# A change to a kernel

A Trainium2 kernel in raw Bass. Each change is traced through the code before it is run; then its result is given, and at the end why.

## The inputs

From the reference program:

~~~python
D_MODEL = 1024
BATCH = 1
SEQ = 256
DEPTH = 2
DEC_BATCH = 8
DEC_SEQ = 4
PAST_LEN = 2048
PAGE_SIZE = 128
N_A_LAYERS = DEPTH // 2
N_B_LAYERS = DEPTH - N_A_LAYERS
N_DENSE = (DEPTH + 1) // 2
N_MOE = DEPTH // 2
CONV_WIDTH = 31
N_HEADS = 16
HEAD_DIM = 64
N_KV_HEADS = 4
GROUP = N_HEADS // N_KV_HEADS
BLOCK = 64
TOP_N = 16
WINDOW = 512
CMP_HIDDEN = 2 * HEAD_DIM
FORCE_SCORE = 1e4
Q_BLOCK = 32
N_BUCKETS = 32
MAX_EXACT = N_BUCKETS // 2
MAX_DISTANCE = 128
D_FF = 2816
N_EXPERTS = 8
TOP_K_EXPERTS = 2
D_FF_EXPERT = 2816
KV_SLOTS = 6
PAGED_SLOTS = 4
EPS = 1e-6
NEG = -1e30
TINY = 1e-30
kernel_name = "yoco_conformer_conv_nsa_decoder_step"
~~~

The reference program's inputs, by name, type and shape:

~~~text
x_prompt: float32 [1, 256, 1024]
x_sample: float32 [8, 4, 1024]
cache_kv: float32 [160, 128, 4, 4, 64]
state_win_kv: float32 [8, 512, 2, 4, 64]
state_conv: float32 [1, 8, 30, 1024]
page_table: int32 [8, 16]
norm_mix: float32 [2, 1024]
norm_ffn: float32 [2, 1024]
norm_kv: float32 [1024]
norm_final: float32 [1024]
conv_w_pw1: float32 [1, 1024, 2048]
conv_b_pw1: float32 [1, 2048]
conv_w_dw: float32 [1, 31, 1024]
conv_b_dw: float32 [1, 1024]
conv_ln_g: float32 [1, 1024]
conv_ln_b: float32 [1, 1024]
conv_w_pw2: float32 [1, 1024, 1024]
conv_b_pw2: float32 [1, 1024]
w_kv: float32 [1024, 1536]
cmp_pos: float32 [2, 64, 64]
cmp_w1: float32 [2, 4096, 128]
cmp_w2: float32 [2, 128, 64]
nsa_w_in: float32 [1, 1024, 1072]
nsa_w_out: float32 [1, 1024, 1024]
rel_bias: float32 [32, 16]
ffn_w_gate: float32 [1, 1024, 2816]
ffn_w_up: float32 [1, 1024, 2816]
ffn_w_down: float32 [1, 2816, 1024]
moe_w_router: float32 [1, 1024, 8]
moe_w_gate: float32 [1, 8, 1024, 2816]
moe_w_up: float32 [1, 8, 1024, 2816]
moe_w_down: float32 [1, 8, 2816, 1024]
~~~

## The kernel

This version passes the check below. Parts that the changes do not touch are left out, as marked.

~~~python
import math
from contextlib import ExitStack
import numpy as np
import concourse.bass as bass
from concourse import mybir
F32 = mybir.dt.float32
I32 = mybir.dt.int32
ALU = mybir.AluOpType
ACT = mybir.ActivationFunctionType
AXX = mybir.AxisListType.X
P = 128
D = 1024
KD = D // P
# ... lines 14 to 17 left out
PAST, PAGE, NPG, NPHYS = 2048, 128, 16, 160
CW = 31
NH, HD, NKV, G = 16, 64, 4, 4
KVC = NKV * HD
# ... lines 22 to 25 left out
NBK = 32
DFF, FC = 2816, 22
NE = 8
GC = 3 * NH
EPS, NEG, TINY, FORCE = 1e-6, -1e30, 1e-30, 1e4
PAIRS = NB // 2
# ... lines 32 to 37 stand in the diff
    nf = np.maximum(n, 1).astype(np.float32)
    large = 16 + (np.log(nf / 16) / math.log(128 / 16) * 16).astype(np.int32)
    return np.where(n < 16, n, np.minimum(large, NBK - 1))
def constants():
    c = {}
    c["ident"] = np.eye(P)
# ... lines 44 to 93 left out
def build(nc, a, out):
    ctx = ExitStack()
    with ctx:
        sem_names = {}
        def sem(name):
            if name not in sem_names:
                sem_names[name] = ctx.enter_context(nc.semaphore(name))
            return sem_names[name]
        base0 = ctx.enter_context(nc.sbuf_tensor("arena", [P, ARENA // 4], F32))
        cursor = [0]
# ... lines 104 to 112 left out
        def take(*shape, parts=P):
            off = cursor[0]
            cursor[0] += int(np.prod(shape))
            return view(off, *shape, parts=parts)
        ring = take(RING, SLOT)
# ... lines 118 to 122 left out
        ident = take(P)
# ... lines 124 to 163 left out
        cursor[0] = R1 + HD * P
# ... lines 165 to 168 left out
        cursor[0] = R1 + 2 * 32 * P
# ... lines 170 to 178 left out
        cursor[0] = CC
# ... lines 180 to 198 left out
        before = take(P)
        flip = take(P)
        earl8 = take(64)
        erow = take(NE)
        assert cursor[0] * 4 <= ARENA
        C1 = CC - 2900
        cursor[0] = C1
# ... lines 206 to 238 left out
        cursor[0] = VHI
# ... lines 240 to 248 left out
        sp = take(2, 4)
# ... lines 250 to 272 left out
        XeT = take(KD, P)
        He = take(FC, P)
        Ye = take(D)
        ee = take(2, 2, P)
# ... lines 277 to 280 left out
        lg = take(3, NE)
        pe8 = take(3, NE)
        rk8 = take(3, NE)
        m8 = take(3, 8)
        mk8 = take(3, NE)
        comb = take(3, NE)
        pfx = take(3, NE)
        far = take(2, 3, NE)
        pick = take(3, 2, NE)
        rid = take(3, 2)
        wgt = take(3, 2)
# ... lines 292 to 302 stand in the diff
        assert top_l0 + D <= C1
        sizes = dict(l0=top_l0, cmp=top_cmp, pa=top_pa, moe=top_moe)
        assert max(sizes.values()) * 4 <= ARENA, (sizes, ARENA // 4)
        ps = ctx.enter_context(nc.psum_tensor("ps", [P, 8, 512], F32))
        xg_dram = nc.dram_tensor("xg_scratch", [(3 * NE + 2) * P, D], F32, kind="Internal").ap()
        yg_dram = nc.dram_tensor("yg_scratch", [3 * NE * P, D], F32, kind="Internal").ap()
# ... lines 309 to 344 left out
        NPRE = len(plan)
        full = [sem(f"ring_full{s}") for s in range(RING)]
        counts, need = [0] * RING, []
# ... lines 348 to 351 left out
        per = [len(range(s, 33, RING)) for s in range(RING)]
        M0 = -(-NPRE // RING) * RING
        START = dict(pw1=0, ffn=8, down=30, kv=41, win=47, wout=51)
        assert START["wout"] + 4 == NPRE
        slot_used = sem("slot_used")
# ... lines 357 to 374 left out
        def shifted(src):
            row, rest = list(src.ap[0]), [list(x) for x in src.ap[1:]]
# ... lines 377 to 381 left out
        def kv_unit(eng, page, pr, u):
# ... lines 383 to 396 left out
            if kt < 4:
                for n, pg in enumerate(pages):
                    row = base0[:, k0 + n * KVC:k0 + (n + 1) * KVC]
# ... lines 400 to 408 left out
        def _(sp):
            def weights(g0, g1):
                for g in range(g0, g1):
                    if g >= RING:
                        sp.wait_ge(slot_used, g - RING + 1)
                    s = g % RING
                    for dst, src in plan[g](ring[:, s, :]):
                        sp.dma_start(dst, src).then_inc(full[s], 16)
            def page(at):
                return sp.value_load(pagesI[0:1, bass.ds(at, 1) if not isinstance(at, int) else slice(at, at + 1)],
                                     min_val=0, max_val=NPHYS - 1)
            sp.dma_start(pagesI, a["page_table"].rearrange("b n -> (b n)").unsqueeze(0)).then_inc(sem("pt_in"), 16)
            for t, (t0, n) in enumerate(TILES):
                src = a["x_prompt"][0, t0:t0 + n] if t < 2 else a["x_sample"].rearrange("b t d -> (b t) d")
                sp.dma_start(xnat[0:n, t, :], src).then_inc(sem("in_x"), 16)
            for j in range(2):
                sp.dma_start(scn[:, j, :], a["state_conv"][0, 4 * j:4 * j + 4].rearrange("b r d -> (b r) d"))\
                   .then_inc(sem("in_x"), 16)
            weights(0, 8)
            sp.wait_ge(sem("pt_in"), 16)
            pages = [page(NPG + n) for n in range(NPG)]
            sp.wait_ge(slot_used, 8)
            for n in range(NPG):
                cmp_page(sp, "cmp_inB", pageB, n, pages[n])
            with sp.Fori(1, NB // 2, 1) as j:
                for h, (name, dst) in enumerate([("cmp_inA", pageA), ("cmp_inB", pageB)]):
                    pages = [page(j * (2 * NPG) + (h * NPG + n)) for n in range(NPG)]
                    sp.wait_ge(sem("cmp_used"), j * 2 + (h - 1))
                    for n, pg in enumerate(pages):
                        cmp_page(sp, name, dst, n, pg)
            sp.wait_ge(sem("cmp_used"), NB - 1)
            for j in range(4):
                sp.dma_start(pw2w[:, j], a["conv_w_pw2"][0][:, j * 256:(j + 1) * 256].rearrange("(k p) n -> p k n", p=P))\
                  .then_inc(sem("pw2_in"), 16)
            sp.wait_ge(sem("cmp_used"), NB)
            weights(8, START["wout"])
            sp.wait_ge(sem("xg_zero"), 26 * 16)
            sp.wait_ge(sem("y_put"), 16 * 16)
            for pr in range(PAIRS):
                for u in range(0, 10, 2):
                    kv_unit(sp, page, pr, u)
            for j in range(2):
                sp.wait_ge(sem("s_unit"), 5 * (PAIRS - 1) + 4 + j)
                weights(START["wout"] + j, START["wout"] + j + 1)
# ... lines 453 to 459 stand in the diff
                    if k < 22:
                        w = a["moe_w_up" if k % 2 else "moe_w_gate"][0]
                        c0 = (k // 2) * 256
                        src = w[bass.ds(e, 1), :, c0:c0 + 256].rearrange("e (k p) n -> p (e k) n", p=P)
                        dst = slot.rearrange("p (k n) -> p k n", k=KD)
                    else:
                        r0 = (k - 22) * 2 * P
                        src = a["moe_w_down"][0][bass.ds(e, 1), r0:r0 + 2 * P, :].rearrange(
# ... lines 468 to 473 stand in the diff
            over = sp.value_load(flag[0:1, 0:1], min_val=0, max_val=1)
            with sp.If(over):
                with sp.Fori(1, 3, 1) as r:
                    with sp.Fori(0, NE, 1) as e:
                        experts(e, r * NE + e)
            for t, (t0, n) in enumerate(TILES):
                sp.wait_ge(sem("y_ready"), t + 1)
                dst = out["y_prompt"][0, t0:t0 + n] if t < 2 else out["y_sample"].rearrange("b t d -> (b t) d")
                sp.dma_start(dst, hN[0:n, t, :]).then_inc(sem("y_stored"), 16)
            sp.wait_ge(sem("y_stored"), 48)
        @block.gpsimd
        def _(gp):
            def page(at):
                return gp.value_load(pagesI[0:1, bass.ds(at, 1) if not isinstance(at, int) else slice(at, at + 1)],
                                     min_val=0, max_val=NPHYS - 1)
            gp.wait_ge(sem("pt_in"), 16)
            gp.wait_ge(sem("x_mm"), KD)
            pages = [page(n) for n in range(NPG)]
            for n, pg in enumerate(pages):
                cmp_page(gp, "cmp_in0", pageA, n, pg)
            gp.wait_ge(sem("pw1_ev"), 4)
            accS = acc[:, :, TP:T].rearrange("p c (b t) -> p c b t", b=NB)
            prod = tprod.rearrange("p c (b t) -> p c b t", b=NB)
            def per_channel(c0):
                return vec[:, c0:c0 + KD].unsqueeze(2).unsqueeze(3).to_broadcast([P, KD, NB, TS])
            nc.gpsimd.tensor_tensor(accS, fullS[:, :, :, 0:TS], per_channel(TAP), ALU.mult).then_inc(sem("tail_acc"), 1)
            gp.wait_ge(sem("tail_acc"), 1)
            nc.gpsimd.tensor_tensor(accS, accS, per_channel(BDW), ALU.add).then_inc(sem("tail_acc"), 1)
            for w in range(1, CW):
                gp.wait_ge(sem("tail_acc"), w + 1)
                nc.gpsimd.tensor_tensor(prod, fullS[:, :, :, w:w + TS], per_channel(TAP + 8 * w), ALU.mult)\
                  .then_inc(sem("tail_prod"), 1)
                gp.wait_ge(sem("tail_prod"), w)
                nc.gpsimd.tensor_tensor(accS, accS, prod, ALU.add).then_inc(sem("tail_acc"), 1)
            gp.wait_ge(sem("cmp_used"), NB)
            nc.gpsimd.tensor_copy(tail.rearrange("p c (b r) -> p c b r", b=NB), fullS[:, :, :, TS:])\
              .then_inc(sem("tail_ready"), 1)
            gp.wait_ge(sem("convout_ready"), 3)
            gp.dma_start(out["conv_prompt"][0, 0], convo[0:30, 0, :]).then_inc(sem("stored"), 16)
            for j in range(2):
                gp.dma_start(out["conv_sample"][0, 4 * j:4 * j + 4].rearrange("b r d -> (b r) d"),
                             convo[0:120, 1 + j, :]).then_inc(sem("stored"), 16)
            gp.wait_ge(sem("stored"), 48)
            nc.gpsimd.memset(zero, 0.0).then_inc(sem("zero_made"), 1)
            gp.wait_ge(sem("zero_made"), 1)
            for b in range(3 * NE + 2):
                gp.dma_start(xg_dram[b * P:(b + 1) * P, :], zero).then_inc(sem("xg_zero"), 16)
            gp.wait_ge(sem("xg_zero"), 26 * 16)
            gp.wait_ge(sem("y_put"), 16 * 16)
            for pr in range(PAIRS):
                for u in range(1, 10, 2):
                    kv_unit(gp, page, pr, u)
            gp.wait_ge(sem("wout_done"), 1)
            gain = a["norm_final"]
            gp.dma_start(gam, bass.AP(tensor=gain.tensor, offset=gain.offset, ap=[[0, P], [1, D]])).then_inc(sem("gam_in"), 16)
            gp.wait_ge(sem("xg_zero"), 26 * 16)
            gp.wait_ge(sem("rid_ready"), 1)
            for t, (t0, n) in enumerate(TILES):
                gp.wait_ge(sem("xr_ev"), t + 1)
                for j in range(2):
                    gp.indirect_dma_start(out=xg_dram[:, :],
                                          out_offset=bass.IndirectOffsetOnAxis(ap=ridI[0:n, 2 * t + j:2 * t + j + 1], axis=0),
                                          in_=Xn[0:n, t, :], in_offset=None).then_inc(sem("xg_out"), 16)
            gp.wait_ge(sem("y_all"), 1)
            for t, (t0, n) in enumerate(TILES):
                for j in range(2):
                    gp.indirect_dma_start(out=Gs[0:n, t, j, :], out_offset=None, in_=yg_dram[:, :],
                                          in_offset=bass.IndirectOffsetOnAxis(ap=ridI[0:n, 2 * t + j:2 * t + j + 1], axis=0))\
                      .then_inc(sem(f"g_in{t}"), 16)
        @block.scalar
        def _(act):
            sc = nc.scalar
            link = Link(act, "act_chain")
            act.dma_start(ident, a["ident"]).then_inc(sem("in_ident"), 16)
# ... lines 548 to 550 left out
            for v, r0, n in rows:
                src = v.rearrange("(n p) -> n p", p=P) if len(v.shape) == 1 else v.rearrange("a (n p) -> (a n) p", p=P)
                act.dma_start(vrow[r0:r0 + n, 0, :], src).then_inc(sem("in_vec"), 16)
# ... lines 554 to 577 left out
            for u in range(4):
                act.wait_ge(slot_used, START["pw1"] + 2 * u + 2)
# ... lines 580 to 586 left out
            def hidden_out(b):
                act.wait_ge(sem("cmp_used"), b + 1)
                bk = 2 * (b % 2)
                sc.activation(hid, ps[:, bk:bk + 2, 0:P], ACT.Copy).then_inc(sem("hid_ev"), 1)
# ... lines 591 to 597 left out
            def blocks_out(b):
                act.wait_ge(sem("co_mm"), b + 1)
                sc.activation(kcT[:, :, b, :], ps[:, 5, 0:2 * NBLK].rearrange("p (a b) -> p a b", a=2), ACT.Copy)
                sc.activation(vc[:, b, :], ps[0:NBLK, 5, 256:256 + KVC], ACT.Copy).then_inc(sem("co_ev"), 1)
# ... lines 602 to 609 left out
            sc.activation(pbias, ps[:, 5, 254:256], ACT.Copy).then_inc(sem("pb_ready"), 1)
# ... lines 611 to 613 left out
            for b in range(1, NB - 1):
                hidden_out(b)
                if b == NB - 2:
                    act.wait_ge(sem("ln_sum"), 1)
                    sc.activation(rstd, ps[:, 6, 0:T], ACT.Copy, scale=1.0 / D).then_inc(sem("ln_mean"), 1)
# ... lines 619 to 649 left out
            def tails_out(j):
                act.wait_ge(sem("convo_mm"), j + 1)
                n, bk = (30 if j == 0 else 120), (2, 6, 2)[j]
                sc.activation(convo[0:n, j, :], ps[0:n, bk:bk + 2, :].rearrange("p a b -> p (a b)"), ACT.Copy)\
# ... lines 654 to 658 left out
            for u in range(11):
                act.wait_ge(slot_used, START["ffn"] + 2 * u + 2)
                if u >= 2:
                    act.wait_ge(sem("ffn_ev"), u - 1)
                bk = 4 * (u % 2)
                sc.activation(e0[:, u % 2], ps[:, bk:bk + 2, 0:T], ACT.Silu).then_inc(sem("ffn_exp"), 1)
            act.wait_ge(sem("zero_made"), 1)
            for b in range(NE, 3 * NE):
                act.dma_start(yg_dram[b * P:(b + 1) * P, :], zero).then_inc(sem("y_put"), 16)
            norm(2)
            act.wait_ge(sem("toe_mm"), 1)
            sc.activation(toe, ps[0:NH, 3, 0:TOE], ACT.Copy).then_inc(sem("toe_ev"), 1)
            act.wait_ge(sem("toe_ev"), 1)
            act.dma_start(toe_dram, toe).then_inc(sem("toe_out"), 16)
            act.wait_ge(sem("toe_out"), 16)
            skew = bass.AP(tensor=toe_dram.tensor, offset=0, ap=[[1, P], [TOE, NH], [1, 2 * P]])
            act.wait_ge(sem("stored"), 48)
            act.dma_start(Tflip, skew).then_inc(sem("toe_in"), 16)
            for j in range(6):
                act.wait_ge(slot_used, START["kv"] + j + 1)
                bk = 4 * (j % 2)
                sc.activation(kv[:, 0:2, j * KVC:(j + 1) * KVC], ps[:, bk:bk + 2, 0:KVC], ACT.Copy)
                for r in range(4):
                    c0 = j * KVC + r * HD
                    ins = sc.activation(kv[0:TSN, 2, c0:c0 + HD], ps[32 * r:32 * r + 32, bk + 2, 0:HD], ACT.Copy)
# ... lines 684 to 694 left out
            for s in range(2):
                act.wait_ge(sem("kt_mm"), s + 1)
                sc.activation(KT[:, s], ps[:, 4 + 2 * s:6 + 2 * s, 0:T], ACT.Copy).then_inc(sem("kt_ev"), 1)
# ... lines 698 to 702 left out
            for j in range(4):
                act.wait_ge(slot_used, START["win"] + j + 1)
# ... lines 705 to 718 left out
            sc.activation(part, ps[:, 0, 0:P], ACT.Copy).then_inc(sem("pch_ready"), 1)
            act.wait_ge(sem("pcmp_used"), 2)
            sc.activation(chid, ps[:, 1, 0:16], ACT.Silu, bias=pbias[:, 0:1])
            sc.activation(chidV, ps[:, 1, 16:32].rearrange("p (k n) -> p k n", k=NKV).unsqueeze(2).to_broadcast([P, NKV, NH, 4]),
                          ACT.Silu, bias=pbias[:, 1:2]).then_inc(sem("pch_ready"), 1)
# ... lines 724 to 734 left out
            def pa_turned(i):
                w, nk = i % 2, P * (i % 2 + 1)
                act.wait_ge(sem("pa_tr"), i + 2)
                sc.activation(PTp[:, w].rearrange("p (q i) c -> p q (i c)", q=2)[:, :, 0:2 * nk],
                              ps[:, 4:6, 0:2 * nk], ACT.Copy).then_inc(sem("pa_pt"), 1)
# ... lines 740 to 746 left out
            sc.activation(PTc, ps[0:64, 6, 0:2 * P].rearrange("p (a b) -> p a b", a=2), ACT.Copy).then_inc(sem("pa_pt"), 1)
# ... lines 748 to 791 left out
            for t, (t0, n) in enumerate(TILES):
                act.wait_ge(sem("hn_mm"), t + 1)
                bk = 2 * (t % 2)
                sc.activation(hN[0:n, t, :], ps[0:n, bk:bk + 2, :].rearrange("p a b -> p (a b)"), ACT.Copy)\
                  .then_inc(sem("hn_ev"), 1)
            def rows_in(n):
                act.wait_ge(sem("xt_mm"), n)
                sc.activation(XeT, ps[:, 0:2, :].rearrange("p a (b c) -> p (a b) c", c=P), ACT.Copy).then_inc(sem("xe_ev"), 1)
            def next_rows(n):
                act.dma_start(XeN, xg_dram[bass.ds(n * P, P), :] if not isinstance(n, int) else xg_dram[n * P:(n + 1) * P, :])\
                   .then_inc(sem("xe_in"), 16)
            act.wait_ge(sem("xg_out"), 6 * 16)
            next_rows(0)
            rows_in(1)
            next_rows(1)
            def experts(turn):
                for u in range(11):
                    v = turn * 11 + u
                    act.wait_ge(slot_used, turn * EPAD + (M0 + 2 * u + 2))
                    act.wait_ge(sem("gu_ev"), v + 1)
                    sc.activation(ee[:, u % 2], ps[:, 2 + u % 2, 0:2 * P], ACT.Silu).then_inc(sem("gu_exp"), 1)
# ... lines 813 to 832 stand in the diff
                sc.activation(Gs[0:n, t, 0, :], hN[0:n, t, :], ACT.Square, accum_out=ssq[0:n, t:t + 1])\
                  .then_inc(sem("fin_sq"), 1)
                act.wait_ge(sem("fin_sq"), t + 1)
                sc.activation(ssq[0:n, t:t + 1], ssq[0:n, t:t + 1], ACT.Sqrt, scale=1.0 / D, bias=eps[0:n, :])\
                  .then_inc(sem("fin_root"), 1)
# ... lines 838 to 840 left out
        def _(dve):
# ... lines 842 to 848 left out
            for c in range(KD):
                dve.wait_ge(sem("x_mm"), c + 1)
                link(v.tensor_copy(hT[:, c, :], ps[:, 1 + c % 4, 0:T]))
                v.tensor_tensor(acc[:, c, :], hT[:, c, :], hT[:, c, :], ALU.mult)\
# ... lines 853 to 857 left out
            def norm_tail(n):
                dve.wait_ge(sem("norm_root"), n + 1)
                link(v.reciprocal(rstd, rstd))
                for c in range(KD):
                    col = NORM[n] + c
                    v.scalar_tensor_tensor(out=xnT[:, c, :], in0=hT[:, c, :], scalar=vec[:, col:col + 1],
                                           in1=rstd, op0=ALU.mult, op1=ALU.mult).then_inc(sem("norm_out"), 1)
            def norm(n, sq):
                for c in (slice(0, KD // 2), slice(KD // 2, KD)):
                    v.tensor_tensor(sq[:, c, :], hT[:, c, :], hT[:, c, :], ALU.mult).then_inc(sem("norm_sq"), 1)
# ... lines 868 to 910 left out
            for c in halves:
                link(v.tensor_tensor(acc[:, c, :], acc[:, c, :], every, ALU.subtract))
                v.tensor_tensor(sqc[:, c, :], acc[:, c, :], acc[:, c, :], ALU.mult).then_inc(sem("ln_centred"), 1)
            dve.wait_ge(sem("ln_root"), 1)
            link(v.reciprocal(rstd, rstd))
            for c in halves:
                v.tensor_tensor(acc[:, c, :], acc[:, c, :], every, ALU.mult).then_inc(sem("ln_hat"), 1)
# ... lines 918 to 926 left out
            for u in range(11):
                dve.wait_ge(sem("ffn_exp"), u + 1)
                e, bk = e0[:, u % 2], 4 * (u % 2)
                v.tensor_tensor(Hf[:, 2 * u:2 * u + 2, :], e, ps[:, bk + 2:bk + 4, 0:T], ALU.mult)\
                 .then_inc(sem("ffn_ev"), 1)
            dve.wait_ge(slot_used, START["down"] + 11)
            link(v.tensor_tensor(hT, hT, ps[:, :, 0:T], ALU.add))
            dve.wait_ge(sem("in_att"), 25 * 16)
            v.memset(rel33[NBK:NBK + 1, :], NEG)
            v.tensor_tensor(RB.rearrange("p (b h t) -> p b h t", b=2, h=NH),
                            rel4.unsqueeze(1).unsqueeze(3).to_broadcast([P, 2, NH, 4]),
                            ownt.unsqueeze(1).unsqueeze(1).to_broadcast([P, 2, NH, 4]), ALU.mult)\
             .then_inc(sem("rb_ready"), 1)
            norm(2, acc)
            dve.wait_ge(sem("stored"), 48)
            for c in range(KD):
                ins = v.scalar_tensor_tensor(out=xnQ[:, c, :], in0=hT[:, c, :], scalar=vec[:, MIX1 + c:MIX1 + c + 1],
                                             in1=rstd, op0=ALU.mult, op1=ALU.mult)
            ins.then_inc(sem("xq_ready"), 1)
            for kvi in range(2):
# ... lines 947 to 953 stand in the diff
            link(v.tensor_scalar(mneg, maskc, -1.0, -NEG, ALU.add, ALU.mult))
            link(v.tensor_tensor(biasc, ps[:, 4, 0:8 * NH].rearrange("p (a b c) -> p a b c", a=2, b=4),
                                 mneg.unsqueeze(3).to_broadcast([P, 2, 4, NH]), ALU.add))
            v.memset(Qbd, 0.0).then_inc(sem("prep1"), 1)
            dve.wait_ge(sem("prep1"), 1)
            dve.wait_ge(sem("q_ev"), 4)
            qv = QT[:, :, TP:T].rearrange("p (a g) (b t) -> p a g b t", a=2, b=NB)
            for q in range(2):
                for pr in range(2):
                    s = slice(64 * q, 64 * q + 64)
# ... lines 964 to 966 left out
            for pr in range(PAIRS):
                dve.wait_ge(sem("gs_mm"), PAIRS)
                tmp = small[:, 16:64].rearrange("p (h b) -> p h b", h=NH)
                link(v.tensor_tensor(tmp, ps[:, 6, pr * GC:(pr + 1) * GC].rearrange("p (h b) -> p h b", h=NH),
                                     rowh.unsqueeze(2).to_broadcast([P, NH, 3]), ALU.mult))
                link(v.tensor_reduce(gateS[:, pr, :], tmp.rearrange("p h b -> p b h"), AXX, ALU.add))
# ... lines 973 to 981 left out
            def blocks_in():
# ... lines 983 to 986 left out
                v.tensor_tensor(Pc, Pc, mc.unsqueeze(3).to_broadcast([P, 2, NH, 4]), ALU.subtract)                 .then_inc(sem("pa_max"), 1)
            def blocks_out():
# ... lines 989 to 994 left out
                v.tensor_tensor(Pc, Pc, cs.unsqueeze(3).to_broadcast([P, 2, NH, 4]), ALU.mult).then_inc(sem("pa_p"), 1)
# ... lines 996 to 1000 left out
            def back(i):
# ... lines 1002 to 1006 left out
                gate = gateP[:, qt, :].rearrange("p (a q g n) -> p a q g n", a=2, q=2, n=3)[:, pr, :, g, 1:3]
                each = sp[:, w, :].rearrange("p (q b) -> p q b", q=2)
                link(v.tensor_tensor(each, each, gate, ALU.mult))
                v.tensor_tensor(Sp[:, w, :, :, 0:nk], Sp[:, w, :, :, 0:nk],
                                each.unsqueeze(3).to_broadcast([P, 2, 2, nk]), ALU.mult).then_inc(sem("pa_p"), 1)
# ... lines 1012 to 1030 left out
            def blocks(pr):
# ... lines 1032 to 1034 left out
                v.tensor_reduce(sm[:, 0:1], x, AXX, ALU.max, negate=True).then_inc(sem("sc_max"), 1)
# ... lines 1036 to 1038 left out
                v.tensor_scalar(Pcs, x, sm[:, 1:2], None, ALU.mult).then_inc(sem("pc_ready"), 1)
                dve.wait_ge(sem("pc_ready"), 2 * pr + 1)
                v.tensor_scalar(x, Pcs, gateS[:, pr, 0:1], None, ALU.mult).then_inc(sem("pc_ready"), 1)
# ... lines 1042 to 1053 left out
            for pr in range(PAIRS):
                sel = selb[:, pr % 2, :]
                for kt in range(4):
                    dve.wait_ge(sem("s_unit"), 5 * pr + kt + 1)
                    bk = 4 + kt % 2
                    v.scalar_tensor_tensor(out=Sx[:, kt * 512:(kt + 1) * 512].rearrange("p (b l) -> p b l", b=8),
                                           in0=ps[:, bk, :].rearrange("p (b l) -> p b l", b=8), scalar=b31,
                                           in1=sel[:, 8 * kt:8 * kt + 8].unsqueeze(2).to_broadcast([P, 8, BLOCK]),
                                           op0=ALU.add, op1=ALU.add).then_inc(sem("s_ev"), 1)
# ... lines 1063 to 1066 left out
                v.tensor_tensor(Sx[:, NS:NS + 4], Sx[:, NS:NS + 4], maskw, ALU.add).then_inc(sem("s_ev"), 1)
# ... lines 1068 to 1077 left out
                v.tensor_reduce(sm[:, 4:5], smx[:, 5:7], AXX, ALU.max, negate=True).then_inc(sem("s_max"), 1)
# ... lines 1079 to 1104 left out
            for j in range(4):
                dve.wait_ge(slot_used, START["wout"] + j + 1)
                ins = v.tensor_tensor(hT[:, 2 * j:2 * j + 2, :], hT[:, 2 * j:2 * j + 2, :], ps[:, 2 * j:2 * j + 2, 0:T],
                                      ALU.add)
            ins.then_inc(sem("wout_done"), 1)
            dve.wait_ge(sem("wout_done"), 1)
            norm(3, sqM)
# ... lines 1112 to 1116 left out
            v.tensor_reduce(m8[:, :, 0:1], lg, AXX, ALU.max, negate=True).then_inc(sem("rt_max"), 1)
            si, sj = lg.unsqueeze(3).to_broadcast([P, 3, NE, NE]), lg.unsqueeze(2).to_broadcast([P, 3, NE, NE])
            link(v.tensor_tensor(rkB, sj, si, ALU.is_equal))
            for t in range(3):
                ins = v.tensor_tensor(rkB[:, t], rkB[:, t], earl8.rearrange("p (a b) -> p a b", a=NE), ALU.mult)
            v.tensor_tensor(rkA, sj, si, ALU.is_gt)
            link(v.memset(small[:, 6:7], 0.0))
            link(v.tensor_tensor(rkA, rkA, rkB, ALU.add))
            link(v.tensor_reduce(rk8, rkA, AXX, ALU.add))
            v.tensor_scalar(mk8, rk8, 2.0, None, ALU.is_lt).then_inc(sem("mk_ready"), 1)
            dve.wait_ge(sem("mk_ready"), 1)
            link(v.memset(pfx, 0.0))
# ... lines 1129 to 1139 stand in the diff
            link(ins)
            gath = rkA.rearrange("p t a b -> p t (a b)")[:, :, 0:2 * NE].rearrange("p t (j e) -> p t j e", j=2)
# ... lines 1142 to 1147 stand in the diff
            link(v.reciprocal(m8[:, :, 1:2], m8[:, :, 1:2]))
# ... lines 1149 to 1157 stand in the diff
                    dve.wait_ge(sem("gu_exp"), g + 1)
                    x, bk = ee[:, u % 2], 2 + u % 2
                    if u == 0:
                        dve.wait_ge(slot_used, turn * EPAD + M0)
# ... lines 1162 to 1169 stand in the diff
                with dve.Fori(1, 3, 1) as r:
                    with dve.Fori(0, NE, 1) as e:
                        turn = r * NE + e
                        experts(e, turn)
            fin = Link(dve, "final_chain")
            dve.wait_ge(sem("gam_in"), 16)
            for t, (t0, n) in enumerate(TILES):
                dve.wait_ge(sem(f"g_in{t}"), 32)
                for j in range(2):
                    ins = v.scalar_tensor_tensor(out=hN[0:n, t, :], in0=Gs[0:n, t, j, :], scalar=wgt[0:n, t, j:j + 1],
                                                 in1=hN[0:n, t, :], op0=ALU.mult, op1=ALU.add)
# ... lines 1181 to 1183 left out
            for t, (t0, n) in enumerate(TILES):
                dve.wait_ge(sem("fin_root"), t + 1)
                fin(v.reciprocal(ssq[0:n, t:t + 1], ssq[0:n, t:t + 1]))
                v.scalar_tensor_tensor(out=hN[0:n, t, :], in0=hN[0:n, t, :], scalar=ssq[0:n, t:t + 1], in1=gam[0:n, :],
                                       op0=ALU.mult, op1=ALU.mult).then_inc(sem("y_ready"), 1)
        @block.tensor
        def _(pe):
            mm, tr = nc.tensor.matmul, nc.tensor.transpose
# ... lines 1192 to 1206 left out
            tr(ps[:, 7, 256:380], vrow[0:124, 2, :], ident[0:124, 0:124]).then_inc(sem("vec_mm"), 1)
# ... lines 1208 to 1226 left out
            def slot(g):
                s, n = need[g]
                pe.wait_ge(full[s], n)
                return ring[:, s, :]
            def cols_view(s):
                return s.rearrange("p (k n) -> p k n", k=KD)
# ... lines 1233 to 1237 left out
            def gated(name, g0, units, first, second):
                for u in range(units):
# ... lines 1240 to 1242 left out
                    for j, off in enumerate((first, second)):
# ... lines 1244 to 1246 left out
                        ins.then_inc(slot_used, 1)
# ... lines 1248 to 1347 left out
            for k in range(11):
# ... lines 1349 to 1353 left out
                ins.then_inc(slot_used, 1)
            norm_sums(2, acc)
            pe.wait_ge(sem("in_att"), 25 * 16)
            pe.wait_ge(sem("rb_ready"), 1)
# ... lines 1358 to 1362 left out
            for j in range(6):
# ... lines 1364 to 1378 left out
                ins.then_inc(slot_used, 1)
# ... lines 1380 to 1387 left out
            for j in range(4):
                if j == 2:
                    pe.wait_ge(sem("kt_ev"), 2)
                w = cols_view(slot(START["win"] + j))
# ... lines 1392 to 1394 left out
                ins.then_inc(slot_used, 1)
# ... lines 1396 to 1406 left out
            x = cpbuf.rearrange("p s b (k d) -> p (s b k) d", k=NKV)
            for i in range(16):
                for kvi in range(2):
                    for half in range(2):
                        d, r = 2 * i + half, 2 * kvi + half
# ... lines 1412 to 1418 stand in the diff
            ins.then_inc(sem("pcmp_used"), 1)
            pe.wait_ge(sem("pch_ready"), 2)
            for k in range(NKV):
                pr, q = divmod(k, 2)
                mm(ps[64 * q:64 * q + 64, 4, pr * 4:(pr + 1) * 4], w2[:, 0, :], chid[:, k * 4:(k + 1) * 4],
# ... lines 1424 to 1430 left out
            for at in range(2 * G):
                for t in range(2):
                    ins = mm(blocks[:, t, at // G, :, at % G, :], QT[:, at, t * P:(t + 1) * P], kcTp[:, at // G],
                             start=True, stop=True, skip_group_check=True)
            ins.then_inc(sem("pa_qk"), 1)
            pe.wait_ge(sem("toe_in"), 16)
            def qk(i):
                g, (pr, qt) = i // 4, divmod(i % 4, 2)
# ... lines 1439 to 1462 left out
            def pv(i):
# ... lines 1464 to 1468 left out
                mm(ps[:, bk, 0:P], Vz[:, pr, g].rearrange("p q d -> p (q d)"), PTc[:, qt, :], start=True, stop=False,
                   skip_group_check=True)
# ... lines 1471 to 1497 left out
            def block_scores(pr):
                if pr:
                    pe.wait_ge(sem("ot_ev"), pr - 1)
                for b2, a2, r in quarters:
                    mm(ps[r, 6, 0:NBLK], query(pr, b2, a2), kcT[:, a2, 2 * pr + b2, :], start=True, stop=False,
                       skip_group_check=True)
# ... lines 1504 to 1534 left out
            def outputs_turned(pr):
                pe.wait_ge(sem("o_ready"), pr + 1)
                tr(ps[:, 6, P:2 * P], Od.rearrange("p a d -> p (a d)"), ident).then_inc(sem("ot_mm"), 1)
# ... lines 1538 to 1543 left out
            for pr in range(PAIRS):
# ... lines 1545 to 1551 left out
                for j in range(2):
# ... lines 1553 to 1555 left out
                    ins = mm(ps[:, 7, 32 * j:32 * j + 32], RB, ohs[:, WIN:WIN + TSN], start=False, stop=True,
                             skip_group_check=True)
# ... lines 1558 to 1579 left out
                for i in range(16):
                    for b2, a2, r in quarters:
                        mm(ps[r, 7, 0:P], PTa[:, i, r], Vp[:, b2, i, a2 * P:(a2 + 1) * P], start=(i == 0), stop=False,
                           skip_group_check=True)
# ... lines 1584 to 1593 left out
                for b2, a2, r in quarters:
                    ins = mm(ps[r, 7, 2 * P:3 * P], PTn[:, 2, r], vc[:, 2 * pr + b2, a2 * P:(a2 + 1) * P], start=True, stop=True,
                             skip_group_check=True)
# ... lines 1597 to 1599 left out
            for j in range(4):
# ... lines 1601 to 1603 left out
                ins.then_inc(slot_used, 1 if j < 3 else 1 + M0 - NPRE)
# ... lines 1605 to 1632 left out
            for t, (t0, n) in enumerate(TILES):
                if t == 2:
                    pe.wait_ge(sem("hn_ev"), 1)
                for c in range(KD):
                    ins = tr(ps[0:n, 2 * (t % 2) + c // 4, (c % 4) * P:(c % 4 + 1) * P], hT[:, c, t0:t0 + n], ident)
                ins.then_inc(sem("hn_mm"), 1)
            def rows_in(n):
                pe.wait_ge(sem("xe_in"), n * 16)
# ... lines 1641 to 1657 stand in the diff
                                ins = mm(dst, w[:, k, c * P:(c + 1) * P], XeT[:, k, :], start=(k == 0), stop=(k == KD - 1))
                        ins.then_inc(slot_used, 1)
                rows_in(turn + 2)
# ... lines 1661 to 1667 stand in the diff
                                     start=(k == 0 and kk == 0), stop=(k == 10 and kk == 1))
                    ins.then_inc(slot_used, 1 if k < 10 else 1 + EPAD - 33)
            pe.wait_ge(sem("hn_ev"), 3)
# ... lines 1671 to 1678 stand in the diff
                with pe.Fori(1, 3, 1) as r:
                    with pe.Fori(0, NE, 1) as e:
                        experts(r * NE + e)
ARENA = 207 * 1024
_OUTS = [("y_prompt", (1, TP, D)), ("y_sample", (NB, TS, D)), ("kv_prompt", (1, TP, 4, NKV, HD)),
# ... lines 1684 to 1700 left out
~~~

## The check

Each version is built for the chip and then run in the instruction-level simulator with its race detector on. The run must end, and the outputs must be finite and agree with the reference within bounds. A version can fail by a data race, a semaphore race, a deadlock, NaN or inf, wrong values, a read of memory that it has not written, or a refusal by the build. The simulator fills memory that was never written with NaN and refuses most reads of bytes that still belong to an earlier tile.

## Change 1, to the kernel above

~~~diff
--- before.py
+++ after.py
@@ -32,6 +32,7 @@
 RING = 5
 SLOT = 2048
 EPAD = 35
+CAP = P - 32
 TOE = 2 * P + P - 1
 def bucket(dist):
     n = np.maximum(dist, 0)
@@ -292,11 +293,22 @@
         ssq = take(3)
         rkA = take(3, NE, NE)
         rkB = take(3, NE, NE)
+        HT = He.rearrange("p a b -> p (a b)")[:, 0:11 * 2 * CAP].rearrange("p (u c) -> p u c", u=11)
+        key8 = take(NE)
+        rank8 = take(NE)
+        place = take(2, NE)
+        cap8 = take(NE)
+        room8 = take(NE)
+        sort8 = take(NE, NE)
+        order8 = take(NE)
+        orderI = base0[0:1, cursor[0]:cursor[0] + NE].bitcast(I32)
+        cursor[0] += NE
         flag = base0[:, cursor[0]:cursor[0] + 1].bitcast(I32)
         flagf = base0[:, cursor[0] + 1:cursor[0] + 2]
         ridI = base0[:, cursor[0] + 2:cursor[0] + 8].bitcast(I32)
         cursor[0] += 8
         sqM = take(KD, T)
+        Hs = sqM.rearrange("p a b -> p (a b)")[:, 0:4 * P].rearrange("p (a b c) -> p a b c", a=2, b=2)
         top_moe = cursor[0]
         assert top_moe <= CC
         zero = view(top_l0, D)
@@ -453,7 +465,8 @@
             sp.wait_ge(sem("pt_tr"), 6 * PAIRS)
             weights(START["wout"] + 2, NPRE)
             sp.wait_ge(sem("o_mm"), PAIRS)
-            def experts(e, turn):
+            def experts(j, turn):
+                e = sp.value_load(orderI[0:1, bass.ds(j, 1)], min_val=0, max_val=NE - 1)
                 for k in range(33):
                     sp.wait_ge(slot_used, turn * EPAD + (M0 + k - RING + 1))
                     slot = ring[:, k % RING, :]
@@ -468,6 +481,7 @@
                             "e (k p) n -> p (e k) n", p=P)
                         dst = slot.rearrange("p (k n) -> p k n", k=2)
                     sp.dma_start(dst, src).then_inc(full[k % RING], 16)
+            sp.wait_ge(sem("rid_ready"), 2)
             with sp.Fori(0, NE, 1) as e:
                 experts(e, e)
             sp.wait_ge(sem("flag_ready"), 1)
@@ -813,20 +827,45 @@
                 rows_in(turn + 2)
                 next_rows(turn + 2)
                 act.wait_ge(slot_used, turn * EPAD + (M0 + 33))
-                act.wait_ge(sem("y_put"), turn * 16 + 16 * 16)
+                act.wait_ge(sem("y_put"), turn * 48 + 16 * 16)
                 sc.activation(Ye, ps[:, 4:6, :].rearrange("p a b -> p (a b)"), ACT.Copy).then_inc(sem("y_ev"), 1)
                 act.wait_ge(sem("y_ev"), turn + 2)
-                act.dma_start(yg_dram[bass.ds(turn * P, P), :], Ye).then_inc(sem("y_put"), 16)
-            with act.Fori(0, NE, 1) as e:
-                experts(e)
+                for r0, n in ((0, 48), (48, 48), (96, 32)):
+                    act.dma_start(yg_dram[bass.ds(turn * P + r0, n), :], Ye[r0:r0 + n, :]).then_inc(sem("y_put"), 16)
+            def fewer(n, turn):
+                def columns_in(u):
+                    act.wait_ge(sem("ht_mm"), n * 11 + (u + 1))
+                    sc.activation(HT[:, u, :], ps[:, 7, 0:2 * CAP], ACT.Copy).then_inc(sem("ht_ev"), 1)
+                for u in range(11):
+                    if u:
+                        columns_in(u - 1)
+                    act.wait_ge(slot_used, turn * EPAD + (M0 + 2 * u + 2))
+                    act.wait_ge(sem("gu_ev"), turn * 11 + (u + 1))
+                    sc.activation(ee[:, u % 2, 0, :], ps[:, 2 + u % 2, 0:P], ACT.Silu)
+                    sc.activation(ee[64:, u % 2, 1, :], ps[0:64, 2 + u % 2, 2 * P:3 * P], ACT.Silu).then_inc(sem("gu_exp"), 1)
+                rows_in(turn + 2)
+                next_rows(turn + 2)
+                columns_in(10)
+                act.wait_ge(slot_used, turn * EPAD + (M0 + 33))
+                act.wait_ge(sem("y_put"), turn * 48 + 16 * 16)
+                y = Ye[:, 0:3 * 256].rearrange("p (g c) -> p g c", g=3)
+                sc.activation(y, ps[:, 4:7, 0:256], ACT.Copy).then_inc(sem("y_ev"), 1)
+                act.wait_ge(sem("y_ev"), turn + 2)
+                for g in range(3):
+                    act.dma_start(yg_dram[bass.ds(turn * P + 32 * g, 32), :].rearrange("t (j c) -> j t c", j=4), y[:, g, :])\
+                       .then_inc(sem("y_put"), 16)
+            with act.Fori(0, 2, 1) as h:
+                experts(h * 4)
+                with act.Fori(0, 3, 1) as s:
+                    fewer(h * 3 + s, h * 4 + (s + 1))
             act.wait_ge(sem("flag_ready"), 1)
             over = act.value_load(flag[0:1, 0:1], min_val=0, max_val=1)
             with act.If(over):
                 with act.Fori(1, 3, 1) as r:
                     with act.Fori(0, NE, 1) as e:
                         experts(r * NE + e)
-                act.wait_ge(sem("y_put"), 16 * 16 + 3 * NE * 16)
-            act.wait_ge(sem("y_put"), 16 * 16 + NE * 16)
+                act.wait_ge(sem("y_put"), 16 * 16 + 3 * NE * 48)
+            act.wait_ge(sem("y_put"), 16 * 16 + NE * 48)
             act.sem_inc(sem("y_all"), 1)
             for t, (t0, n) in enumerate(TILES):
                 act.wait_ge(sem("summed"), t + 1)
@@ -947,7 +986,7 @@
                 c0 = 80 * kvi
                 first, second = (ident[:, c:c + 16].rearrange("p (b k) -> p k b", k=NKV) for c in (c0, c0 + 32))
                 ins = v.tensor_tensor(fold[:, kvi, :].rearrange("p (k b) -> p k b", k=NKV), first, second, ALU.add)
-            ins.then_inc(sem("fold_made"), 1)
+            ins.then_inc(sem("rb_ready"), 1)
             dve.wait_ge(sem("bias_mm"), 1)
             v.tensor_copy(b31, ps[:, 5, 0:1])
             mneg = small[:, 8:16].rearrange("p (a b) -> p a b", a=2)
@@ -1129,11 +1168,26 @@
             dve.wait_ge(sem("pfx_mm"), 1)
             v.tensor_copy(pfx[:, 0:2, :], ps[:, 5, 0:16].rearrange("p (t e) -> p t e", t=2))
             link(v.tensor_copy(pfx[0:TSN, 2, :], ps[0:TSN, 5, 16:24]))
-            for r in range(2):
-                ins = v.tensor_scalar(far[:, r], pfx, float(P * (r + 1)), float((NE - 1) * P), ALU.is_ge, ALU.mult)
-            link(ins)
-            v.tensor_tensor(pfx, pfx, erow.unsqueeze(1).to_broadcast([P, 3, NE]), ALU.add)
+            count = ps[:, 5, 24:32]
+            link(v.scalar_tensor_tensor(out=key8, in0=count, scalar=float(NE * P), in1=erow, op0=ALU.mult, op1=ALU.subtract))
+            link(v.tensor_tensor(sort8, key8.unsqueeze(1).to_broadcast([P, NE, NE]),
+                                 key8.unsqueeze(2).to_broadcast([P, NE, NE]), ALU.is_gt))
+            link(v.tensor_reduce(rank8, sort8, AXX, ALU.add))
+            v.tensor_scalar(cap8, rank8, 2.0, float(P - CAP), ALU.is_lt, ALU.mult)
+            v.tensor_scalar(place[:, 1], rank8, 1.0, 3.0, ALU.is_equal, ALU.mult)
+            link(v.scalar_tensor_tensor(out=place[:, 0], in0=rank8, scalar=2.0, in1=rank8, op0=ALU.is_ge, op1=ALU.subtract))
+            link(v.scalar_tensor_tensor(out=key8, in0=rank8, scalar=5.0, in1=place[:, 0], op0=ALU.is_ge, op1=ALU.subtract))
+            v.tensor_scalar(cap8, cap8, float(CAP), None, ALU.add)
+            link(v.tensor_tensor(place[:, 0], key8, place[:, 1], ALU.add))
+            v.tensor_scalar(room8, cap8, -1.0, float(NE * P), ALU.mult, ALU.add)
+            link(v.tensor_tensor(pfx, pfx, cap8.unsqueeze(1).to_broadcast([P, 3, NE]), ALU.subtract))
+            link(v.tensor_scalar(place[:, 1], place[:, 0], float(P), None, ALU.mult))
+            link(v.tensor_scalar(far[:, 1], pfx, float(P), float((NE - 1) * P), ALU.is_ge, ALU.mult))
+            link(v.scalar_tensor_tensor(out=far[:, 0], in0=pfx, scalar=0.0, in1=room8.unsqueeze(1).to_broadcast([P, 3, NE]),
+                                        op0=ALU.is_ge, op1=ALU.mult))
+            link(v.tensor_tensor(place[:, 0], place[:, 1], cap8, ALU.add))
             link(v.tensor_tensor(far[:, 0], far[:, 0], far[:, 1], ALU.add))
+            link(v.tensor_tensor(pfx, pfx, place[:, 0].unsqueeze(1).to_broadcast([P, 3, NE]), ALU.add))
             link(v.tensor_tensor(pfx, pfx, far[:, 0], ALU.add))
             for j in range(2):
                 ins = v.tensor_scalar(pick[:, :, j, :], rk8, float(j), None, ALU.is_equal)
@@ -1142,6 +1196,12 @@
             link(v.tensor_tensor(gath, pick, pfx.unsqueeze(2).to_broadcast([P, 3, 2, NE]), ALU.mult))
             link(v.tensor_reduce(rid, gath, AXX, ALU.add))
             v.tensor_copy(ridI, rid.rearrange("p t j -> p (t j)")).then_inc(sem("rid_ready"), 1)
+            row = place[0:1, 1]
+            link(v.tensor_tensor(sort8[0:1], row.unsqueeze(1).to_broadcast([1, NE, NE]),
+                                 erow[0:1].unsqueeze(2).to_broadcast([1, NE, NE]), ALU.is_equal))
+            link(v.tensor_tensor(sort8[0:1], sort8[0:1], erow[0:1].unsqueeze(1).to_broadcast([1, NE, NE]), ALU.mult))
+            link(v.tensor_reduce(order8[0:1], sort8[0:1], AXX, ALU.add))
+            v.tensor_scalar(orderI, order8[0:1], 1.0 / P, None, ALU.mult).then_inc(sem("rid_ready"), 1)
             dve.wait_ge(sem("rt_exp"), 1)
             link(v.tensor_tensor(pe8, pe8, mk8, ALU.mult))
             link(v.tensor_reduce(m8[:, :, 1:2], pe8, AXX, ALU.add))
@@ -1149,9 +1209,9 @@
             link(v.tensor_tensor(comb, pe8, m8[:, :, 1:2].to_broadcast([P, 3, NE]), ALU.mult))
             link(v.tensor_tensor(pick, pick, comb.unsqueeze(2).to_broadcast([P, 3, 2, NE]), ALU.mult))
             link(v.tensor_reduce(wgt, pick, AXX, ALU.add))
-            v.tensor_reduce(flagf, ps[:, 5, 24:32], AXX, ALU.max).then_inc(sem("cnt_ready"), 1)
-            dve.wait_ge(sem("cnt_ready"), 1)
-            v.tensor_scalar(flag, flagf, float(P), None, ALU.is_gt).then_inc(sem("flag_ready"), 1)
+            link(v.tensor_tensor(key8, ps[:, 5, 24:32], cap8, ALU.subtract))
+            link(v.tensor_reduce(flagf, key8, AXX, ALU.max))
+            v.tensor_scalar(flag, flagf, 0.0, None, ALU.is_gt).then_inc(sem("flag_ready"), 1)
             def experts(e, turn):
                 for u in range(11):
                     g = turn * 11 + u
@@ -1162,8 +1222,19 @@
                     v.tensor_tensor(He[:, 2 * u:2 * u + 2, :], x,
                                     ps[:, bk, 2 * P:].rearrange("p (a b) -> p a b", a=2), ALU.mult)\
                      .then_inc(sem("gu_ev"), 1)
-            with dve.Fori(0, NE, 1) as e:
-                experts(e, e)
+            def fewer(n, turn):
+                for u in range(11):
+                    x, w, bk = ee[:, u % 2], u % 2, 2 + u % 2
+                    dve.wait_ge(sem("gu_exp"), turn * 11 + (u + 1))
+                    if u >= 2:
+                        dve.wait_ge(sem("ht_mm"), n * 11 + (u - 1))
+                    v.tensor_tensor(Hs[:, w, 0, :], x[:, 0, :], ps[:, bk, P:2 * P], ALU.mult)
+                    v.tensor_tensor(Hs[64:, w, 1, :], x[64:, 1, :], ps[64:, bk, 2 * P:3 * P], ALU.mult)\
+                     .then_inc(sem("gu_ev"), 1)
+            with dve.Fori(0, 2, 1) as h:
+                experts(h, h * 4)
+                with dve.Fori(0, 3, 1) as s:
+                    fewer(h * 3 + s, h * 4 + (s + 1))
             dve.wait_ge(sem("flag_ready"), 1)
             over = dve.value_load(flag[0:1, 0:1], min_val=0, max_val=1)
             with dve.If(over):
@@ -1412,7 +1483,7 @@
                         ins = mm(ps[32 * r:32 * r + 32, 0, 0:P], x[:, :, d], w1[:, kvi, d, :], start=(i == 0),
                                  stop=(i == 15), skip_group_check=True)
             ins.then_inc(sem("pcmp_used"), 1)
-            pe.wait_ge(sem("fold_made"), 1)
+            pe.wait_ge(sem("rb_ready"), 2)
             pe.wait_ge(sem("pch_ready"), 1)
             for kvi in range(2):
                 ins = mm(ps[:, 1, 16 * kvi:16 * kvi + 16], part, fold[:, kvi, :], start=True, stop=True)
@@ -1641,17 +1712,17 @@
                 for c in range(KD):
                     ins = tr(ps[:, c // 4, (c % 4) * P:(c % 4 + 1) * P], XeN[:, c * P:(c + 1) * P], ident)
                 ins.then_inc(sem("xt_mm"), 1)
+            def eslot(turn, k):
+                s = k % RING
+                pe.wait_ge(full[s], turn * (16 * per[s]) + (counts[s] + 16 * (k // RING + 1)))
+                return ring[:, s, :]
             def experts(turn):
-                def eslot(k):
-                    s = k % RING
-                    pe.wait_ge(full[s], turn * (16 * per[s]) + (counts[s] + 16 * (k // RING + 1)))
-                    return ring[:, s, :]
                 pe.wait_ge(sem("xe_ev"), turn + 1)
                 for u in range(11):
                     pe.wait_ge(sem("gu_ev"), turn * 11 + (u + 1))
                     bk = 2 + u % 2
                     for j in range(2):
-                        w = cols_view(eslot(2 * u + j))
+                        w = cols_view(eslot(turn, 2 * u + j))
                         for c in range(2):
                             dst = ps[:, bk, (2 * j + c) * P:(2 * j + c + 1) * P]
                             for k in range(KD):
@@ -1661,7 +1732,7 @@
                 pe.wait_ge(sem("y_ev"), turn + 1)
                 pe.wait_ge(sem("gu_ev"), turn * 11 + 13)
                 for k in range(11):
-                    w = eslot(22 + k).rearrange("p (k n) -> p k n", k=2)
+                    w = eslot(turn, 22 + k).rearrange("p (k n) -> p k n", k=2)
                     for kk in range(2):
                         for c in range(2):
                             ins = mm(ps[:, 4 + c, :], He[:, 2 * k + kk, :], w[:, kk, 512 * c:512 * (c + 1)],
@@ -1671,8 +1742,59 @@
             rows_in(1)
             pe.sem_inc(sem("y_ev"), 1)
             pe.sem_inc(sem("gu_ev"), 2)
-            with pe.Fori(0, NE, 1) as e:
-                experts(e)
+            def fewer(n, turn):
+                def quarter(j):
+                    return slice(32 * j, 32 * j + 32)
+                def columns_out(u):
+                    pe.wait_ge(sem("gu_ev"), turn * 11 + (u + 3))
+                    if u:
+                        pe.wait_ge(sem("ht_ev"), n * 11 + u)
+                    tr(ps[:, 7, 0:P], Hs[:, u % 2, 0, :], ident)
+                    tr(ps[:, 7, P:2 * CAP], Hs[64:, u % 2, 1, :], ident[64:, 64:]).then_inc(sem("ht_mm"), 1)
+                pe.wait_ge(sem("xe_ev"), turn + 1)
+                for u in range(11):
+                    pe.wait_ge(sem("gu_ev"), turn * 11 + (u + 1))
+                    bk = 2 + u % 2
+                    gate = cols_view(eslot(turn, 2 * u))
+                    for k in range(KD):
+                        for j in range(4):
+                            g, h = divmod(j, 2)
+                            mm(ps[quarter(j), bk, 0:P], XeT[:, k, quarter(g)], gate[:, k, h * P:(h + 1) * P], start=(k == 0),
+                               stop=(k == KD - 1), skip_group_check=True)
+                    if u:
+                        columns_out(u - 1)
+                    up = cols_view(eslot(turn, 2 * u + 1))
+                    for k in range(KD):
+                        for j in range(4):
+                            m, h = divmod(j, 2)
+                            ins = mm(ps[quarter(j), bk, 2 * P:3 * P], XeT[:, k, quarter(2)], (gate, up)[m][:, k, h * P:(h + 1) * P],
+                                     start=(k == 0), stop=(k == KD - 1), skip_group_check=True)
+                    ins.then_inc(slot_used, 1)
+                    for k in range(KD):
+                        for j in range(4):
+                            g, h = divmod(j, 2)
+                            ins = mm(ps[quarter(j), bk, P:2 * P], XeT[:, k, quarter(g)], up[:, k, h * P:(h + 1) * P], start=(k == 0),
+                                     stop=(k == KD - 1), skip_group_check=True)
+                    ins.then_inc(slot_used, 1)
+                rows_in(turn + 2)
+                pe.wait_ge(sem("y_ev"), turn + 1)
+                for k in range(11):
+                    if k == 1:
+                        columns_out(10)
+                    if k in (0, 10):
+                        pe.wait_ge(sem("ht_ev"), n * 11 + (10 if k == 0 else 11))
+                    w = eslot(turn, 22 + k).rearrange("p (k n) -> p k n", k=2)
+                    for kk in range(2):
+                        for g in range(3):
+                            for j in range(4):
+                                ins = mm(ps[quarter(j), 4 + g, 0:256], HT[:, k, 64 * g + 32 * kk:64 * g + 32 * kk + 32],
+                                         w[:, kk, 256 * j:256 * (j + 1)], start=(k == 0 and kk == 0), stop=(k == 10 and kk == 1),
+                                         skip_group_check=True)
+                    ins.then_inc(slot_used, 1 if k < 10 else 1 + EPAD - 33)
+            with pe.Fori(0, 2, 1) as h:
+                experts(h * 4)
+                with pe.Fori(0, 3, 1) as s:
+                    fewer(h * 3 + s, h * 4 + (s + 1))
             pe.wait_ge(sem("flag_ready"), 1)
             over = pe.value_load(flag[0:1, 0:1], min_val=0, max_val=1)
             with pe.If(over):
~~~

### Trace

1. Hunks in order.
- `CAP` = 96.
- Arena: `HT` views `He` as [P,11,192]. `key8`, `rank8`, `place`, `cap8`, `room8`, `sort8`, `order8`, `orderI` are new. `Hs` views 512 elements of `sqM`.
- SP: the expert id comes from `orderI` after `rid_ready` >= 2.
- ACT: `y_put` grows 48 per turn, `fewer` is added, and loops run 2 x (1 `experts` + 3 `fewer`).
- DVE: `fold_made` becomes a second `rb_ready`. Routing by rank, `orderI`, flag against `cap8`, and `fewer` are added.
- PE: waits `rb_ready` 2, hoists `eslot`, adds `fewer` on banks 2-7, semaphores `ht_mm`, `ht_ev`.

2. Space. `HT` needs 11*192 = 2112 of 2816 elements, and `Hs` 512 of 8*T. New takes: 8+8+16+8+8+64+8 = 120, plus 8 for `orderI`, so 128 words (512 bytes) per partition. `assert top_moe <= CC` uses bases in omitted lines, so the total cannot be formed. Growth is small.

3. Ranks. `key8` = count*1024 - `erow`; the old `pfx + erow` use and the row layout make `erow` e*128. Keys are distinct, and `rank8[i]` counts larger keys. Place = rank + 3*(rank==1) - (rank>=2) + (rank>=5): ranks 0..7 give 0, 4, 1, 2, 3, 5, 6, 7. That is a bijection, with the two largest at turns 0 and 4, exactly where `experts(h * 4)` runs. `cap8` is 128 for those two, 96 otherwise.

4. Rows. With `pfx` = pos - cap, adding place*128 + cap gives pos + place*128. From pos >= cap, room 1024 - cap gives 1024 + place*128 + pos - cap. From pos - cap >= 128, another 896 lands in the third group. For cap 96, pos 96 goes to row 1024 + place*128, turn 8 + place. The overflow loop uses turn `r * NE + e` and `orderI[e]`, the same expert. Rows 96..127 of a small turn are named by no index, so leaving them unwritten in `yg_dram` reaches no gather.

5. DVE hazards: the Trainium skill says the DRAIN does not protect a same-engine read after write. `cap8` is first written without `link`, but the linked `place[:, 0]` write stands between it and the add. The second `cap8` write and unlinked `place[:, 1]` are each followed by a linked instruction before a reader. `room8` is followed by linked `pfx`. `far[:, 0]`, `far[:, 1]` and the final `place[:, 0]` are linked. `key8` is rewritten for the flag after its readers. Each instruction has at most one PSUM tensor, `count`. Its matmul is omitted; the old code read those columns with no later PE wait visible than `pfx_mm`, and over all partitions.

6. `orderI`. `sort8[s,e]` = (place[e]*128 == s*128), times `erow[e]`, summed, times 1/128 gives e exactly. All on partition 0. The `rid_ready` increments are in DVE order, so gpsimd's wait for 1 means `ridI` and SP's wait for 2 means `orderI`. SP has already issued all weights through `NPRE`, so routing does not depend on anything behind its wait. `rb_ready` likewise has two ordered DVE increments and PE waits for 1, then 2.

7. Gate/up matmuls: can a `start` clear an open group? For quadrant j, columns 0:128 run k = 0..7 to the end, then 256:384, then 128:256. The four interleaved writes per k use four different quadrants. No group is open when another `start` hits its bank and quadrant. Shapes are lhsT [128,32], rhs [128,128], output [32,128] at partitions 0/32/64/96. Legal.

8. Third token group: gate at partitions 0..63, up at 64..127. ACT moves the SiLU to `ee[64:]`; DVE multiplies partitions 64.. with 64.. in `ps` and writes `Hs[64:]`. The first two groups align on all 128 partitions. Every byte transposed is written: `Hs[:,w,0]` in full, `Hs[64:,w,1]`.

9. Transpose and down. Columns of `HT[:,u]` are 64g + 32h + t: 0..127 from the first transpose, 128..191 from `Hs[64:]` with `ident[64:, 64:]`, both starting at partition 64. Could these two conflict in bank 7? Their row ranges overlap, since the first uses all 128 rows; the skill's measured row-tile collision concerns different tiles of one tiling mode, which this is not. The down matmul reads 64g + 32kk, matching hidden half kk. Output [32,256] lies at quadrant j of bank 4+g, one group per bank and quadrant.

10. Handshake in `fewer(0, 1)`. `gu_ev` begins the turn at 13. PE u=0 waits 12 and u=1 waits 13. Then `columns_out(0)` waits 14, DVE's unit 0, and increments `ht_mm` to 1. ACT u=1 takes `columns_in(0)` (ht_mm >= 1) before its SiLU, giving `ht_ev` 1. `columns_out(1)` at u=2 waits `gu_ev` 15 and `ht_ev` 1. Both come from work PE already enabled. DVE u=2 waits `ht_mm` 1 before reusing `Hs[0]`. Middle u=6: DVE waits `ht_mm` 5, unit 4 transposed. Good.

11. Last trip. ACT u=10 does `columns_in(9)`, giving `ht_ev` 10, then `rows_in`. PE does `rows_in`, k=0 with `ht_ev` >= 10, then `columns_out(10)` at k=1 with `gu_ev` 11+13 = 24. ACT's `rows_in` needs only PE's earlier transposes, then `columns_in(10)` gives 11, which k=10 awaits. No cycle. The next turn's unit 0 shares bank 2 with unit 10: `gu_ev` 24 has been seen. For n=1, `columns_out(0)` waits no `ht_ev`, but k=10 already waited 11. The last n=5 ends at 66, consistent with n*11.

12. `HT` over `He`: turn 1's first `columns_in` follows a `slot_used` wait from turn 1, past turn 0's down matmuls in PE order. DVE's `He` write at turn 4 waits `slot_used` 4*35 + M0; `fewer` adds 22 + 10 + 3 = 35. ACT's wait for +33 is met only by the last increment of 3. Slot release also fits: the first increment follows the last gate read, the second the last up read.

13. Output. `y_put` starts at 256, is 304 after turn 0, and turn 1 waits 304 before touching `Ye`; the end is 256 + 8*48 = 640. All waits are full totals, as the skill demands for shared DMA semaphores. Banks 4..6 are rewritten only after `y_ev` >= turn+1, with ACT's copy carrying that increment. In the DMA, source [128,256] walks (j t), c and destination walks j, t, c as [4,32,256]. Order and count (32768) agree, though ranks differ. Whether the builder accepts unequal shapes is not settled by printed lines; the Trainium skill does not say.

14. Flag: `key8` = count - cap, max, > 0, linked before use. Bank 5 is first overwritten by turn 0's down pass, after `gu_ev` 13, which follows these DVE reads.

15. Weighing: no ordering or value fault was found. The riskiest new access is PE's read of `HT` behind ACT's writes, closed by `pe.wait_ge(sem("ht_ev"), n * 11 + (10 if k == 0 else 11))`. The remaining doubt is a build refusal over the reshaped output DMA or the unseen space limit. The forecast is a pass.

Verdict before the run: it passes the check (chance of passing: 77 in 100).

### Result

The version failed with a semaphore race.

~~~text
SemaphoreRace: The program ends on core 0 but no engine of the core is ordered after these semaphore increments. Wait for each on core 0 before the program ends (a plain Pool drain also waits for Pool's own DMAs):
  semaphore $217 xe_in: Activation (I-5044) (incremented it to 160)
~~~

## Trying a fix

The message says no engine is ordered after the increment that brings `xe_in` to 160. ACT issues `next_rows(0)`, `next_rows(1)` and one `next_rows(turn + 2)` in each of eight turns: ten loads, 160. PE's last `rows_in(turn + 2)` waits for 9 * 16 = 144. Before the change, the last `y_put` store had 128 rows, so its increments followed the load on all 16 rings and the final `y_put` wait covered it. Now the last turn is `fewer`; its stores to `"t (j c) -> j t c"` have outer dimension 4. By the Trainium skill's DMA page this means four engines, leaving twelve rings uncovered. The repair must wait on `xe_in` itself before `y_all`, for either branch; shape-dependent ring order is not a substitute. The overflow total is (3 * NE + 2) * 16.

~~~diff
--- before.py
+++ after.py
@@ -866,5 +866,7 @@
                         experts(r * NE + e)
                 act.wait_ge(sem("y_put"), 16 * 16 + 3 * NE * 48)
+                act.wait_ge(sem("xe_in"), (3 * NE + 2) * 16)
             act.wait_ge(sem("y_put"), 16 * 16 + NE * 48)
+            act.wait_ge(sem("xe_in"), (NE + 2) * 16)
             act.sem_inc(sem("y_all"), 1)
             for t, (t0, n) in enumerate(TILES):
~~~

Ten loads reach 160 and 26 reach 416, so both waits can be met and each counts every load of its branch. In the overflow branch the later loads follow PE's wait for 160, so the second wait races with none of them. No memory or earlier handshake changes. The remaining risk is a fault that this end-of-program check hid, such as wrong values from the reshaped stores; the run reached its end, which makes a pass likely. Chance of passing: 88 in 100.

The patched version passed the check.

The run confirms that the added waits order the last `xe_in` increment; the patched version was not run on a chip. The patch cures the fault. It holds `y_all` until the tenth load has landed, as the wait for the full-width store did before the change. The try said that the repair must wait on `xe_in` itself before `y_all`. That is too strict: a wait on `xe_in` at any point between the last load and the end would do, and so would a later waited store on ACT's queue that uses all 16 rings, as the version before the change shows. The message's 160 fits eight turns, so the wait for 416 inside the overflow branch is likely untested. That branch ends in `experts` stores of 48, 48 and 32 rows, each on 16 engines by the same rule, so its last load had its cover without that wait.

## Why change 1 failed

The deciding rule is in the Trainium skill's DMA page: a DMA's semaphore write on one engine lands only after that engine's earlier writes, so a store orders an earlier load only on the engines that both use. The full-width store gave that cover before the change.

Chip harm is unclear: the last `XeN` is never read, and later stores and gathers take time, but nothing printed guarantees that the increment lands before the end.

The trace in hindsight. No step visited `xe_in`. Step 13 said "All waits are full totals, as the skill demands for shared DMA semaphores". It checked only `y_put` (256 + 8*48 = 640 is right) and assumed that nothing else rested on that wait.

Step 13 also saw the [4,32,256] destination and, beyond order and count, asked only whether the builder takes unequal shapes. The same shape shows the lost cover. The builder took it, as the runs show.

Step 11 mentioned `rows_in` in the last trip without counting the load issued behind it. Step 9 closed the bank 7 question by setting the measured collision apart from this case, which is no proof, though the patched version passed with those lines. Step 15's "no ordering or value fault was found" left this ordering fault standing, and its forecast of a pass was wrong.

To carry over. When a change reshapes or replaces a DMA whose wait also stands in for earlier DMAs on its queue, compute k for the old and new patterns. Where, as here, an earlier DMA on all 16 engines has no wait of its own, check that the waited DMAs behind it still use all 16, or give that DMA a wait.
